# A change to a kernel

A Trainium2 kernel in Tile for eight cores. Each change is traced through the code before it is run; then its result is given, and at the end why.

## The inputs

From the reference program:

~~~python
D_MODEL = 1024
BATCH = 1
SEQ = 1024
DEPTH = 2
N_MIXERS = 2
N_HEADS = 16
HEAD_DIM = D_MODEL // N_HEADS
Q_BLOCK = 128
SSM_GROUP = 16
N_GROUPS = D_MODEL // SSM_GROUP
SSM_STATE = 64
D_FF = 4 * D_MODEL
DT_MIN = 0.001
DT_MAX = 0.1
EPS = 1e-6
N_ATTN_LAYERS = (DEPTH + 1) // 2
N_SSM_LAYERS = DEPTH // 2
kernel_name = "fox_s5_interleaved_hybrid"
_drawn_inputs = setup_float32
def setup_float32(seed: int = 0) -> dict:
    key = jax.random.key(0)
    ks = jax.random.split(key, 20)
    D, H, G, P, C = D_MODEL, N_HEADS, N_GROUPS, SSM_STATE, SSM_GROUP
    nA, nS = N_ATTN_LAYERS, N_SSM_LAYERS
    nrm = jax.random.normal
    x = nrm(ks[0], (BATCH, SEQ, D), jnp.float32)
    norm_mix_g = 1.0 + 0.02 * nrm(ks[1], (DEPTH, D), jnp.float32)
    norm_mlp_g = 1.0 + 0.02 * nrm(ks[2], (DEPTH, D), jnp.float32)
    attn_w_in = nrm(ks[3], (nA, D, 3 * D + H), jnp.float32) * D ** -0.5
    attn_b_f = jax.random.uniform(ks[4], (nA, H), jnp.float32, 1.0, 6.0)
    attn_q_g = 1.0 + 0.02 * nrm(ks[5], (nA, HEAD_DIM), jnp.float32)
    attn_k_g = 1.0 + 0.02 * nrm(ks[6], (nA, HEAD_DIM), jnp.float32)
    attn_w_out = nrm(ks[7], (nA, D, D), jnp.float32) * D ** -0.5
    ssm_w_in = nrm(ks[8], (nS, D, D), jnp.float32) * D ** -0.5
    ssm_a_re = -0.5 * (1.0 + 0.02 * nrm(ks[9], (nS, G, P), jnp.float32))
    ssm_a_im = jnp.broadcast_to(jnp.pi * jnp.arange(P, dtype=jnp.float32), (nS, G, P))
    ssm_b_re = nrm(ks[10], (nS, G, P, C), jnp.float32) * (2.0 * C) ** -0.5
    ssm_b_im = nrm(ks[11], (nS, G, P, C), jnp.float32) * (2.0 * C) ** -0.5
    ssm_c_re = nrm(ks[12], (nS, G, C, P), jnp.float32) * (2.0 * P) ** -0.5
    ssm_c_im = nrm(ks[13], (nS, G, C, P), jnp.float32) * (2.0 * P) ** -0.5
    ssm_log_dt = jax.random.uniform(ks[14], (nS, G), jnp.float32,
                                    math.log(DT_MIN), math.log(DT_MAX))
    ssm_d = nrm(ks[15], (nS, D), jnp.float32)
    ssm_w_glu = nrm(ks[16], (nS, D, 2 * D), jnp.float32) * D ** -0.5
    mlp_w1 = nrm(ks[17], (DEPTH, D, D_FF), jnp.float32) * D ** -0.5
    mlp_w2 = nrm(ks[18], (DEPTH, D_FF, D), jnp.float32) * D_FF ** -0.5
    return {"x": x, "norm_mix_g": norm_mix_g, "norm_mlp_g": norm_mlp_g,
            "attn_w_in": attn_w_in, "attn_b_f": attn_b_f, "attn_q_g": attn_q_g,
            "attn_k_g": attn_k_g, "attn_w_out": attn_w_out,
            "ssm_w_in": ssm_w_in, "ssm_a_re": ssm_a_re, "ssm_a_im": ssm_a_im,
            "ssm_b_re": ssm_b_re, "ssm_b_im": ssm_b_im, "ssm_c_re": ssm_c_re,
            "ssm_c_im": ssm_c_im, "ssm_log_dt": ssm_log_dt, "ssm_d": ssm_d,
            "ssm_w_glu": ssm_w_glu, "mlp_w1": mlp_w1, "mlp_w2": mlp_w2}
def setup_float32(seed=0):
    import zlib
    import numpy as np
    out = dict(_drawn_inputs(seed))
    spreads = {}
    factors = {'norm_mix_g': 4.603,
     'attn_q_g': 8.0,
     'attn_k_g': 8.0,
     'ssm_a_re': 64.0,
     'ssm_a_im': 27.104,
     'ssm_b_re': 35.448,
     'ssm_b_im': 38.448,
     'ssm_c_re': 37.176,
     'ssm_c_im': 39.352,
     'ssm_log_dt': 33.6,
     'norm_mlp_g': 6.731}
    for name, (base, spread) in spreads.items():
        noise = np.random.default_rng([zlib.crc32(name.encode()), seed]).standard_normal(out[name].shape)
        drawn = base * np.exp(spread * noise) if base else spread * noise
        out[name] = __import__('jax').numpy.asarray(drawn.astype(out[name].dtype))
    for name, factor in factors.items():
        out[name] = (out[name] * factor).astype(out[name].dtype)
    return out
def setup_inputs():
    return {k: jnp.asarray(v).astype(jnp.bfloat16) for k, v in setup_float32(0).items()}
~~~

## The kernel

This version passes the check below. Parts that the changes do not touch are left out, as marked.

~~~python
import math
import concourse.bass as bass
from concourse import mybir
from concourse.masks import make_identity
ALL = [list(range(8))]
F32 = mybir.dt.float32
BF = mybir.dt.bfloat16
FP16 = mybir.dt.float16
ACT = mybir.ActivationFunctionType
OP = mybir.AluOpType
AX = mybir.AxisListType
CORES = ("core_a", "core_b", "hbm")
PC = ((0, 1), (1, 1), (2, 2), (4, 2), (6, 2))
KP = [(q, k - k0) for q, (k0, n) in enumerate(PC) for k in range(k0, k0 + n)]
P = 128
D = 1024
S = 1024
KT = 8
HD = 64
L = 16
NCH = S // L
EPS = 1e-6
EARLY = 2
TWO_PI = 2.0 * math.pi
C1 = 6.28125
C2 = TWO_PI - 6.28125
MAGIC = 12582912.0
PI_CLAMP = 3.1415925
MASK = -1.0e30
# ... lines 30 to 43 left out
def kernel(tc, ins, outs):
    nc = tc.nc
    V, A, T, G = nc.vector, nc.scalar, nc.tensor, nc.gpsimd
    out = outs[0]
    from contextlib import ExitStack
    with ExitStack() as st:
        st.enter_context(tc.manual_schedule())
        cst = st.enter_context(tc.tile_pool(name="cst", bufs=1))
        wp = st.enter_context(tc.tile_pool(name="wp", bufs=1))
        wk = st.enter_context(tc.tile_pool(name="wk", bufs=2))
        big = st.enter_context(tc.tile_pool(name="big", bufs=1))
        at_st = ExitStack()
        at = at_st.enter_context(tc.tile_pool(name="at", bufs=1))
        ps_st = ExitStack()
        psp = ps_st.enter_context(tc.tile_pool(name="psp", bufs=2, space=bass.MemoryType.PSUM))
        prn = [0]
        def pr_at(b, dt=F32):
            return psp.tile([P, 512 if dt == F32 else 1024], dt, tag=f"p{b}", name="psr", bufs=1, offset=2048 * b)
        def pr(dt=F32):
            prn[0] += 1
            return pr_at((prn[0] - 1) % 8, dt)
        def pt2(dt=F32):
            return psp.tile([P, 1024 if dt == F32 else 2048], dt, tag="c", name="psc", offset=4096)
        def pta(dt=F32):
            return psp.tile([P, 512 if dt == F32 else 1024], dt, tag="a", name="psa", offset=0)
        def ptb(dt=F32):
            return psp.tile([P, 512 if dt == F32 else 1024], dt, tag="b", name="psb", offset=12288)
        idf = cst.tile([P, P], F32, name="idf")
        make_identity(nc, idf[:])
        idh = cst.tile([P, P], FP16, name="idh")
        V.tensor_copy(idh[:], idf[:])
        idb = cst.tile([P, P], BF, name="idb")
        V.tensor_copy(idb[:], idf[:])
        mhalf = cst.tile([P, 8], F32, name="mhalf")
        G.memset(mhalf[:], -0.5)
        wz = cst.tile([P, 512], BF, name="wz")
        G.memset(wz[:], 0.0)
        def warm(n, bank, cols=512):
            t = bank()
            for _ in range(n):
                T.matmul(t[:, 0:cols], lhsT=wz[:, 0:P], rhs=wz[:, 0:cols], start=True, stop=True)
        hT = [at.tile([P, 8, n, P], FP16, name=f"hT{q}") for q, (k0, n) in enumerate(PC)]
        ag_st = ExitStack()
        ccx = ag_st.enter_context(tc.collective(replica_groups=ALL, shared_outs=[h[:] for h in hT], sems=len(PC)))
        xo = big.tile([P, D], BF, name="xo", tag="res", bufs=3)
        nc.sync.dma_start(out=xo[:], in_=ins["x"][0])
        gg = cst.tile([32, P], BF, name="gg")
# ... lines 91 to 94 left out
        wq = at.tile([P, KT, 386], BF, name="wq")
        qkg = cst.tile([P, 2], BF, name="qkg")
        bfb = cst.tile([P, 2], BF, name="bfb")
        def wq_load(segs, h):
            for s in segs:
                nc.sync.dma_start(
                    out=wq[:, 4 * h:4 * h + 4, s * P:(s + 1) * P],
                    in_=win[:, 4 * h:4 * h + 4, bass.ds(pid * P + s * D, P)]
                )
# ... lines 104 to 108 left out
        def qk_small():
            with nc.allow_non_contiguous_dma(reason="small parameters"):
                nc.sync.dma_start(out=bfb[:], in_=ins["attn_b_f"][0].partition_broadcast(P))
                for hh in range(2):
                    nc.sync.dma_start(out=qkg[hh * 64:hh * 64 + 64, 0:1], in_=ins["attn_q_g"].rearrange("o d -> d o"))
                    nc.sync.dma_start(out=qkg[hh * 64:hh * 64 + 64, 1:2], in_=ins["attn_k_g"].rearrange("o d -> d o"))
        pa_ = cst.tile([P, 3, 4], BF, name="pa_")
        Bb = cst.tile([P, 2, 4, 16], BF, name="Bb")
        Cn = cst.tile([P, 2, 2, 64], BF, name="Cn")
        dv = cst.tile([P, 1], BF, name="dv")
        def load16(src, name, after=None):
            t = wp.tile([P, 8, D], BF, name=name, tag="w16", bufs=5)
            if after is not None:
                G.tensor_copy(t[0:1, 0, 0:1], after[0:1].rearrange("p a b c -> p (a b c)")[:, 0:1] if len(after.shape) == 4
                              else after[0:1, 0, 0:1])
            nc.sync.dma_start(out=t[:], in_=src)
            return t
        def rows(w):
            return w.rearrange("(k p) c -> p k c", p=P)
        def load_w1(l, after=None):
            t = wp.tile([P, KT, 512], BF, name=f"w1_{l}", tag="w1")
            if after is not None:
                G.tensor_copy(t[0:1, 0, 0:1], after[0:1, 0, 0:1])
            nc.sync.dma_start(out=t[:], in_=rows(ins["mlp_w1"][l]))
            return t
        w2v = [ins["mlp_w2"][l].rearrange("(r f p) c -> p f r c", p=P, f=4) for l in range(2)]
        def small_loads():
            with nc.allow_non_contiguous_dma(reason="small parameters"):
                nc.sync.dma_start(out=dv[:], in_=ins["ssm_d"].rearrange("o d -> d o"))
                for g2 in range(2):
# ... lines 139 to 141 left out
                    nc.sync.dma_start(out=pa_[hs, 2, :],
                                        in_=ins["ssm_log_dt"][0].rearrange("(q g) -> g q", g=2)[g2].partition_broadcast(64))
                    for ri, nm_ in enumerate(("ssm_b_re", "ssm_b_im")):
                        nc.sync.dma_start(out=Bb[hs, ri], in_=ins[nm_][0].rearrange("(q g) p c -> g p q c", g=2)[g2])
                for ri, nm_ in enumerate(("ssm_c_re", "ssm_c_im")):
                    for dup in range(2):
                        nc.sync.dma_start(out=Cn[:, ri, dup, :], in_=ins[nm_][0].rearrange("g c p -> (g c) p"))
        gall = cst.tile([P, 4, KT], F32, name="gall")
        gmf, glf = gall[:, 0:2, :], gall[:, 2:4, :]
        scv = cst.tile([P, 2], F32, name="scv")
        def rstd(ss, n, m, name):
            t = wk.tile([P, m], F32, name=name + "a", tag="rs_a%d" % m, bufs=4)
            G.tensor_scalar(out=t[:], in0=ss, scalar1=1.0 / n, scalar2=EPS, op0=OP.mult, op1=OP.add)
            r = wk.tile([P, m], F32, name=name + "b", tag="rs_b%d" % m, bufs=4)
            G.tensor_tensor(out=r[:], in0=t[:], in1=mhalf[:, 0:m], op=OP.pow)
            return r
# ... lines 158 to 162 left out
        dum = cst.tile([P, 2], F32, name="dum")
        A.activation(out=dum[:, 0:1], in_=mhalf[:, 0:1], func=ACT.Softplus)
        junk = wk.tile([P, D], BF, name="junk", bufs=1)
        ss0 = wk.tile([P, 1], F32, name="ss0")
        A.activation(out=junk[:], in_=xo[:], func=ACT.Square, accum_out=ss0[:])
        r0 = rstd(ss0[:], D, 1, "r0")
        xn = at.tile([P, D], FP16, name="xn")
        hq = []
# ... lines 171 to 173 left out
        for q, (k0, n) in enumerate(PC):
# ... lines 175 to 178 left out
            dst = at.tile([P, n, P], FP16, name=f"hq{q}")
            V.tensor_tensor(out=dst[:], in0=tp[:, 0:n * P].rearrange("p (k t) -> p k t", k=n),
                            in1=gmf[:, 0, k0:k0 + n].unsqueeze(2).to_broadcast([P, n, P]), op=OP.mult)
            hq.append(dst)
            if q == 1:
# ... lines 184 to 191 left out
        w03 = wp.tile([P, 8, D], BF, name="w2_0_3", tag="w16", bufs=5)
        w2[0].append(w03)
        for q in range(len(PC)):
            inc = ccx.remote_dma_broadcast_einops(hT[q][:], hq[q][:], remote_sem=ccx.sems[q],
                                                  repeat="R p k t -> S p R k t")
            ccx.wait_inc(ccx.sems[q], inc, acquire=[hT[q][:]])
        ag_st.close()
        one1 = cst.tile([P, 1], F32, name="one1")
        G.memset(one1[:], 1.0)
        tri = cst.tile([P, P], F32, name="tri")
# ... lines 202 to 204 left out
        ones = cst.tile([P, P], F32, name="ones")
        G.memset(ones[:], 1.0)
        mkq = cst.tile([P, P], BF, name="mkq")
# ... lines 208 to 210 left out
        qT = [at.tile([66, S], FP16, name="qT0"), at.tile([P, S], FP16, name="qT1")]
        kT = [at.tile([66, S], FP16, name="kT0"), at.tile([P, S], FP16, name="kT1")]
        AR = [slice(64, 66), slice(0, 2)]
        A0 = [slice(64, 65), slice(0, 1)]
        G.memset(qT[1][0:64, :], 0.0)
        G.memset(kT[1][0:64, :], 0.0)
        for hh in range(2):
            G.memset(qT[hh][AR[hh], :], 1.0)
            G.memset(qT[hh][A0[hh], :], 64.0)
        bm = cst.tile([P, 4, 32], F32, name="bm")
        G.memset(bm[:], 1.0)
# ... lines 222 to 226 left out
        NA = (L + 1) * 4
        NR = 4 * NCH
        io = cst.tile([P, L + 1], F32, name="io")
        G.iota(io[:], pattern=[[1, L + 1]], base=0, channel_multiplier=0, allow_small_or_imprecise_dtypes=True)
        ion = cst.tile([P, NCH], F32, name="ion")
        G.iota(ion[:], pattern=[[1, NCH]], base=0, channel_multiplier=0, allow_small_or_imprecise_dtypes=True)
        vv = at.tile([P, 8, 2, HD + 1], BF, name="vv")
        G.memset(vv[:, :, :, HD:HD + 1], 1.0)
        ka = at.tile([P, 8, 2, 2], FP16, name="ka")
        snd = big.tile([P, 8, P], BF, name="snd", tag="snd")
        fb = at.tile([P, 8, 2], F32, name="fb")
        V.tensor_scalar(out=scv[:, 0:1], in0=qkg[:, 0:1], scalar1=0.125, scalar2=None, op0=OP.mult)
        V.tensor_copy(scv[:, 1:2], qkg[:, 1:2])
        sc = {}
        def sm(name, n=4):
            sc[name] = cst.tile([P, n], F32, name="s_" + name)
            return sc[name][:]
        def tt(o, a, b, op):
            V.tensor_tensor(out=o, in0=a, in1=b, op=op)
        def ts(o, a, s1, op0, s2=None, op1=OP.bypass):
            if s2 is None:
                V.tensor_scalar(out=o, in0=a, scalar1=s1, scalar2=None, op0=op0)
            else:
                V.tensor_scalar(out=o, in0=a, scalar1=s1, scalar2=s2, op0=op0, op1=op1)
        def stt(o, a, s, b, op0, op1):
            V.scalar_tensor_tensor(out=o, in0=a, scalar=s, in1=b, op0=op0, op1=op1)
        def gtt(o, a, b, op):
            G.tensor_tensor(out=o, in0=a, in1=b, op=op)
        def gts(o, a, s1, op0, s2=None, op1=OP.bypass):
            if s2 is None:
                G.tensor_scalar(out=o, in0=a, scalar1=s1, scalar2=None, op0=op0)
            else:
                G.tensor_scalar(out=o, in0=a, scalar1=s1, scalar2=s2, op0=op0, op1=op1)
        def reduce_angle(o, a, tmp):
            gts(tmp, a, 1.0 / TWO_PI, OP.mult, MAGIC, OP.add)
            gts(tmp, tmp, -MAGIC, OP.add)
            gts(o, tmp, -C1, OP.mult)
            gtt(o, o, a, OP.add)
            gts(tmp, tmp, -C2, OP.mult)
            gtt(o, o, tmp, OP.add)
            gts(o, o, PI_CLAMP, OP.min, -PI_CLAMP, OP.max)
        ang = cst.tile([P, NA + NR], F32, name="ang")
        angt = cst.tile([P, NA + NR], F32, name="angt")
        angr = cst.tile([P, NA + NR], F32, name="angr")
        mg = cst.tile([P, L + 1, 4], F32, name="mg")
        rx = cst.tile([P, L + 1, 4], F32, name="rx")
        mone = cst.tile([P, 4], F32, name="mone")
        are, aim, ldt, dt = sm("are"), sm("aim"), sm("ldt"), sm("dt")
        xx, th, thr, tmp4, tnh, phi, phr = (sm(n_) for n_ in ("xx", "th", "thr", "tmp4", "tnh", "phi", "phr"))
        em1, mag, den, rden, t1, t2 = (sm(n_) for n_ in ("em1", "mag", "den", "rden", "t1", "t2"))
        def prep_a():
            G.memset(mone[:], -1.0)
            G.tensor_copy(are, pa_[:, 0, :])
            G.tensor_copy(aim, pa_[:, 1, :])
            A.activation(out=dt, in_=pa_[:, 2, :], func=ACT.Exp)
            gtt(t1, are, are, OP.mult)
            gtt(t2, aim, aim, OP.mult)
            gtt(den, t1, t2, OP.add)
            gtt(rden, den, mone[:], OP.pow)
            gtt(xx, dt, are, OP.mult)
            gtt(th, dt, aim, OP.mult)
            A.activation(out=tnh, in_=xx, func=ACT.Tanh, scale=0.5)
            gtt(rx[:], io[:].unsqueeze(2).to_broadcast([P, L + 1, 4]), xx.unsqueeze(1).to_broadcast([P, L + 1, 4]), OP.mult)
            A.activation(out=mg[:], in_=rx[:], func=ACT.Exp)
            reduce_angle(thr, th, tmp4)
            gts(phi, thr, float(L), OP.mult)
            reduce_angle(phr, phi, tmp4)
            gts(t1, tnh, -1.0, OP.mult, 1.0, OP.add)
            gtt(t2, t1, mone[:], OP.pow)
            gts(em1, tnh, 2.0, OP.mult)
            gtt(em1, em1, t2, OP.mult)
            gts(mag, em1, 1.0, OP.add)
            gtt(ang[:, 0:NA].rearrange("p (r q) -> p r q", q=4), io[:].unsqueeze(2).to_broadcast([P, L + 1, 4]),
                thr.unsqueeze(1).to_broadcast([P, L + 1, 4]), OP.mult)
            gtt(ang[:, NA:].rearrange("p (q n) -> p q n", q=4), phr.unsqueeze(2).to_broadcast([P, 4, NCH]),
                ion[:].unsqueeze(1).to_broadcast([P, 4, NCH]), OP.mult)
            reduce_angle(angr[:], ang[:], angt[:])
        qns = {}
        pqs = [None] * 8
        s4s, r4s = {}, {}
        def proj(i, k, n=384):
            q, kk = KP[k]
            T.matmul(pqs[i][:, 0:n], lhsT=hT[q][:, i, kk, :], rhs=wq[:, k, 0:n], start=k == 0, stop=k == KT - 1)
        def fbias(i):
            V.tensor_tensor(out=fb[:, i, :], in0=pqs[i][:, 384:386], in1=bfb[:], op=OP.add)
        def fmm():
            pf = pr_at(7)
            for i in range(6, 8):
                for k in range(KT):
                    T.matmul(pf[:, 2 * i:2 * i + 2], lhsT=hT[KP[k][0]][:, i, KP[k][1], :], rhs=wq[:, k, 384:386],
                             start=k == 0, stop=k == KT - 1)
            V.tensor_tensor(out=fb[:, 6:8, :], in0=pf[:, 12:16].rearrange("p (i h) -> p i h", h=2),
                            in1=bfb[:].unsqueeze(1).to_broadcast([P, 2, 2]), op=OP.add)
        def stats(i):
            sq = at.tile([P, 4, HD], F32, name="sq", bufs=2)
            A.activation(out=sq[:], in_=pqs[i][:, 0:256].rearrange("p (a d) -> p a d", a=4), func=ACT.Square)
            if i // 2 not in s4s:
                s4s[i // 2] = wk.tile([P, 2, 4], F32, name="s4", bufs=4)
            V.tensor_reduce(out=s4s[i // 2][:, i % 2], in_=sq[:], axis=AX.X, op=OP.add)
        def rqk(g):
            r4s[g] = rstd(s4s[g][:].rearrange("p a b -> p (a b)"), HD, 8, "rqk")
        def vcopy(i):
            A.copy(vv[:, i, :, 0:HD], pqs[i][:, 256:384].rearrange("p (a d) -> p a d", a=2))
        def norm(i):
            qn = at.tile([P, 4, HD], FP16, name="qn", bufs=4)
            qns[i] = qn
            V.tensor_tensor(out=qn[:], in0=pqs[i][:, 0:256].rearrange("p (a d) -> p a d", a=4),
                            in1=r4s[i // 2][:, 4 * (i % 2):4 * (i % 2) + 4].unsqueeze(2).to_broadcast([P, 4, HD]), op=OP.mult)
        def qkt(g):
            tsl = slice(2 * g * P, (2 * g + 2) * P)
            for a, dst in ((0, qT), (1, kT)):
                pk = pta(FP16) if g else pr_at(2 + a, FP16)
                for j in range(2):
                    T.transpose(pk[:, j * P:(j + 1) * P],
                                qns[2 * g + j][:, 2 * a:2 * a + 2, :].rearrange("p a d -> p (a d)"), idh[:])
                for hh in range(2):
                    rw = slice(64 * hh, 64 * hh + 64)
                    src = pk[rw, 0:256]
                    if a == 0:
                        V.tensor_scalar(out=dst[hh][rw, tsl], in0=src, scalar1=scv[rw, a:a + 1], scalar2=None,
                                        op0=OP.mult)
                    else:
                        A.activation(out=dst[hh][rw, tsl], in_=src, func=ACT.Copy, scale=scv[rw, a:a + 1])
        lf = at.tile([P, 2, 8], F32, name="lf")
        accp = at.tile([P, 2, 9], F32, name="accp")
        def gate1():
            A.activation(out=lf[:].rearrange("p h i -> p i h"), in_=fb[:], func=ACT.Softplus, scale=-1.0)
            V.memset(accp[:, :, 0:1], 0.0)
            for hh in range(2):
                V.tensor_tensor_scan(out=accp[:, hh, 1:9], data0=ones[:, 0:8], data1=lf[:, hh, :], initial=0.0,
                                     op0=OP.mult, op1=OP.add)
        def gate2():
            pc = pr_at(7)
            pcv = pc[:, 0:16].rearrange("p (h i) -> p h i", h=2)
            T.matmul(pcv, lhsT=tri[:], rhs=lf[:], start=True, stop=False)
            T.matmul(pcv, lhsT=ones[:], rhs=accp[:, :, 0:8], start=False, stop=True)
            pci = pc[:, 0:16].rearrange("p (h i) -> p i h", h=2)
            V.tensor_scalar(out=ka[:, :, :, 0], in0=pci, scalar1=1.0 / 64, scalar2=None, op0=OP.mult)
            V.scalar_tensor_tensor(out=ka[:, :, :, 1], in0=ka[:, :, :, 0], scalar=-64.0, in1=pci, op0=OP.mult,
                                   op1=OP.add)
        def gate3(i0, i1):
            pk = pr_at(7, FP16)
            for hh in range(2):
                for i in range(i0, i1):
                    T.transpose(pk[AR[hh], i * P:(i + 1) * P], ka[:, i, hh, :], idh[:])
            def out_(hh):
                A.copy(kT[hh][AR[hh], i0 * P:i1 * P], pk[AR[hh], i0 * P:i1 * P])
            return out_
        s1s, Ps, sums, pos = {}, {}, {}, {}
        ORDER = (0, 1, 2, 3, 7, 6, 5, 4)
        def scores(u):
            i, hh = ORDER[u // 2], u % 2
            sl = slice(i * P, (i + 1) * P)
            n = (i + 1) * P
            s1 = pr_at(2 + u) if u < 2 else pt2()
            for c0 in range(0, n, 512):
                c1 = min(n, c0 + 512)
                last = c1 == n
                T.matmul(s1[:, c0:c1], lhsT=qT[hh][:, sl], rhs=kT[hh][:, c0:c1], start=True, stop=not last)
                if last:
                    T.matmul(s1[:, n - P:n], lhsT=idb[:], rhs=mkq[:], start=False, stop=True)
            nm = wk.tile([P, 1], F32, name="nm", bufs=4)
            V.tensor_reduce(out=nm[:], in_=s1[:, 0:n], axis=AX.X, op=OP.max, negate=True)
            s1s[u] = (s1, nm, n)
        def expo(u):
            s1, nm, n = s1s.pop(u)
            Pm = at.tile([P, S], BF, name="Pm", bufs=3)
            A.activation(out=Pm[:, 0:n], in_=s1[:, 0:n], func=ACT.Exp, bias=nm[:])
            Ps[u] = Pm
        def ptrans(u):
            i, hh = ORDER[u // 2], u % 2
            tp = pta(BF)
            for j in range(i + 1):
                T.transpose(tp[:, j * P:(j + 1) * P], Ps[u][:, j * P:(j + 1) * P], idb[:])
            PT = at.tile([P, S], BF, name="PT", bufs=3)
            (V.tensor_copy if hh == 0 or u >= 13 else A.copy)(PT[:, 0:(i + 1) * P], tp[:, 0:(i + 1) * P])
            Ps[u] = PT
        def pv(u):
            i, hh = ORDER[u // 2], u % 2
            if hh == 0:
                pos[i] = ptb()
            po = pos[i]
            for j in range(i + 1):
                T.matmul(po[:, hh * 65:(hh + 1) * 65], lhsT=Ps[u][:, j * P:(j + 1) * P], rhs=vv[:, j, hh, :],
                         start=j == 0, stop=j == i)
            if hh == 1:
                pov = po[:, 0:130].rearrange("p (h d) -> p h d", h=2)
                rec = wk.tile([P, 2, 1], F32, name="rec")
                V.reciprocal(out=rec[:], in_=pov[:, :, HD:HD + 1])
                on = wk.tile([P, 2, HD], BF, name="on")
                V.tensor_tensor(out=on[:], in0=pov[:, :, 0:HD], in1=rec[:].to_broadcast([P, 2, HD]), op=OP.mult)
                sums[i] = on
        def otr(t):
            i = ORDER[t]
            pot = ptb(BF)
            T.transpose(pot[:, 0:P], sums[i][:].rearrange("p h d -> p (h d)"), idb[:])
            A.copy(snd[:, i, :], pot[:, 0:P])
        def step(s):
            if s < 16:
                scores(s)
            if 0 <= s - 2 < 16:
                ptrans(s - 2)
            if s < 16:
                expo(s)
            if 0 <= s - 3 < 16:
                pv(s - 3)
            if s >= 5 and s % 2 == 1 and (s - 5) // 2 < 8:
                otr((s - 5) // 2)
        def projq(q, tiles):
            for i in tiles:
                for k in range(PC[q][0], sum(PC[q])):
                    proj(i, k, 386 if i < 6 else 384)
        warm(4, pr)
        for i, b in enumerate((2, 3, 0, 1, 4, 5)):
            pqs[i] = pr_at(b)
        for q in range(4):
            projq(q, range(6))
        projq(4, (0, 1))
        stats(0)
        stats(1)
        rqk(0)
        projq(4, (2, 3))
        stats(2)
        stats(3)
        rqk(1)
        for i in range(4):
            fbias(i)
        projq(4, (4, 5))
        fmm()
        fbias(4)
        fbias(5)
        gate1()
        stats(4)
        stats(5)
        rqk(2)
        pqs[7] = pr_at(6)
        for q in range(3):
            projq(q, (7,))
        gate2()
        for q in range(3, 5):
            projq(q, (7,))
        vcopy(0)
        vcopy(1)
        A.activation(out=dum[:, 1:2], in_=one1[:], func=ACT.Exp)
        gate_a = gate3(0, 2)
        gate_a(0)
        gate_a(1)
        norm(0)
        norm(1)
        qkt(0)
        gate_b = gate3(2, 8)
        norm(2)
        norm(3)
        vcopy(2)
        vcopy(3)
        gate_b(0)
        step(0)
        qkt(1)
        gate_b(1)
        step(1)
        norm(4)
        norm(5)
        stats(7)
        pqs[6] = pr_at(7)
        for q in range(5):
            projq(q, (6,))
        vcopy(4)
        vcopy(5)
        vcopy(7)
        step(2)
        qkt(2)
        stats(6)
        rqk(3)
        vcopy(6)
        step(3)
        norm(6)
        norm(7)
        qkt(3)
        for s in range(4, 7):
            step(s)
        prep_a()
        for s in range(7, 20):
            step(s)
        def alltoall(dst, src, behind=None):
            with tc.collective(replica_groups=ALL, shared_outs=[dst], sems=1) as cc:
                (recv,) = cc.sems
                inc = cc.remote_dma_broadcast_einops(dst, src, remote_sem=recv, rearrange="R p S t -> S p R t")
                if behind:
                    behind()
                cc.wait_inc(recv, inc, acquire=[dst])
        def half(w, l, f, h, after):
            G.tensor_copy(w[0:1, 4 * h, 0:1], after)
            nc.sync.dma_start(out=w[:, 4 * h:4 * h + 4, :], in_=w2v[l][:, f, 4 * h:4 * h + 4, :])
        oT = big.tile([P, 8, P], BF, name="oT", tag="za")
        alltoall(oT[:], snd[:], lambda: half(w03, 0, 3, 0, idb[0:1, 0:1]))
        warm(4, pt2)
        ps_st.close()
        ps8 = st.enter_context(tc.tile_pool(name="ps8", bufs=8, space=bass.MemoryType.PSUM))
        def pb(dt=F32):
            return ps8.tile([P, 512 if dt == F32 else 1024], dt, tag="p", name="psb")
        at_st.close()
        sp = st.enter_context(tc.tile_pool(name="sp", bufs=1, reuse_waits="tile"))
        sn = sp.tile([P, NA + NR], F32, name="sn")
        cs = sp.tile([P, NA + NR], F32, name="cs")
        c1m = sp.tile([P, NA + NR], F32, name="c1m")
        A.activation(out=cs[:], in_=angr[:], func=ACT.Sin, scale=0.5)
        A.activation(out=sn[:], in_=angr[:], func=ACT.Sin)
        def tquarter(src, g, k0, n, name, pt):
            dst = big.tile([P, n, P], BF, name=name, tag=f"xT{k0}")
            tp = pt[:, 256:512].bitcast(BF)
            for k in range(n):
                c0 = (k0 + k) * P
                T.transpose(tp[:, k * P:(k + 1) * P], src[:, c0:c0 + P], idb[:])
            V.tensor_tensor(out=dst[:], in0=tp[:, 0:n * P].rearrange("p (k t) -> p k t", k=n),
                            in1=g[:, k0:k0 + n].unsqueeze(2).to_broadcast([P, n, P]), op=OP.mult)
            return dst
        def mlp(l, piece, xin, after_ag):
            np_ = len(PC)
            gat = [big.tile([P, 8, n, P], BF, name=f"gat{l}_{q}", tag=f"gat{q}") for q, (k0, n) in enumerate(PC)]
            accs, pts, xT = {}, {}, {}
            def mm(f, c, k):
                q, kk = KP[k]
                if (f, c) not in accs:
                    accs[f, c] = pb()
                T.matmul(accs[f, c][:], lhsT=w1[l][:, k, f * P:(f + 1) * P],
                         rhs=gat[q][:, 4 * c:4 * c + 4, kk, :], start=k == 0, stop=k == KT - 1)
            def tq(q):
                k0, n = PC[q]
                xT[q] = tquarter(xin, glf[:, l, :], k0, n, f"xT{l}_{q}", pts[q])
            with tc.collective(replica_groups=ALL, shared_outs=[g[:] for g in gat], sems=np_) as cc:
                for q in range(np_ + 1):
                    if q < np_:
                        pts[q] = piece(P * PC[q][0], P * PC[q][1])
                    if 1 <= q < np_:
                        tq(q - 1)
                def bcast(q):
                    inc = cc.remote_dma_broadcast_einops(gat[q][:], xT[q][:], remote_sem=cc.sems[q],
                                                         repeat="R p k t -> S p R k t")
                    cc.wait_inc(cc.sems[q], inc, acquire=[gat[q][:]])
# ... lines 566 to 572 left out
            junk = wk.tile([P, D], BF, name="junk", bufs=1)
            ss = wk.tile([P, 1], F32, name="ssm")
            A.activation(out=junk[:], in_=xin[:], func=ACT.Square, accum_out=ss[:])
            ms = wk.tile([P, 1], F32, name="msm")
            V.tensor_scalar(out=ms[:], in0=ss[:], scalar1=1.0 / D, scalar2=EPS, op0=OP.mult, op1=OP.add)
            r2 = wk.tile([P, 1], F32, name="r2m")
            V.reciprocal(out=r2[:], in_=ms[:])
# ... lines 580 to 585 left out
            aT = big.tile([P, 4, S], BF, name=f"aT{l}", tag="aT")
            aR = [big.tile([P, 8, P], BF, name=f"aR{l}_{f}", tag=f"aR{f}") for f in range(4)]
            for f in range(4):
                for c in range(2):
                    for k in range(4, 8):
                        mm(f, c, k)
                    rl = wk.tile([P, 512], BF, name="rl", bufs=4)
# ... lines 593 to 603 left out
        def mlp2(l, aR, ps, c0, c1, f):
            for rr in range(8):
                T.matmul(ps, lhsT=aR[f][:, rr, :], rhs=w2[l][f][:, rr, c0:c1],
                         start=f == 0 and rr == 0, stop=f == 3 and rr == 7)
        x2 = big.tile([P, D], BF, name="x2", tag="res", bufs=3)
        x3 = big.tile([P, D], BF, name="x3", tag="res", bufs=3)
        def piece0(c0, w_):
            cw = slice(c0, c0 + w_)
            pt = pb()
            for k in range(KT):
                T.matmul(pt[:, 0:w_], lhsT=oT[:, k, :], rhs=wo[:, k, cw], start=k == 0, stop=k == KT - 1)
            V.tensor_tensor(out=x2[:, cw], in0=pt[:, 0:w_], in1=xo[:, cw], op=OP.add)
            return pt
        nre, nim, sre, sim_ = sm("nre"), sm("nim"), sm("sre"), sm("sim")
        a1 = slice(4, 8)
        PW = sp.tile([P, 2, L + 1, 4], F32, name="PW")
        sB = sp.tile([P, 2, 4, 16], F32, name="sB")
        u1 = sp.tile([P, 4, 16], F32, name="u1")
        u2 = sp.tile([P, 4, 16], F32, name="u2")
        bc = lambda a: a.unsqueeze(2).to_broadcast([P, 4, 16])
        Zz = [sp.tile([P, L, 4, 32], BF, name=f"Zz{ri}") for ri in range(2)]
        Cw = [sp.tile([P, L, 4, 32], BF, name=f"Cw{ri}") for ri in range(2)]
        q1 = sp.tile([P, L, 4, 16], F32, name="q1", tag="q1")
        q2 = sp.tile([P, L, 4, 16], F32, name="q2", tag="q2")
        def cplx(dst, pw0, src, conj_sign):
            pw = lambda ri: PW[:, ri, pw0:pw0 + L, :].unsqueeze(3).to_broadcast([P, L, 4, 16])
            sb = lambda ri: src[:, ri].unsqueeze(1).to_broadcast([P, L, 4, 16])
            for ri in range(2):
                tt(q1[:], pw(0), sb(ri), OP.mult)
                tt(q2[:], pw(1), sb(1 - ri), OP.mult)
                for g2 in range(2):
                    hs = slice(g2 * 64, g2 * 64 + 64)
                    o = dst[ri][hs, :, :, g2 * 16:(g2 + 1) * 16].rearrange("p l q c -> p (l q) c")
                    i1 = q1[hs].rearrange("p l q c -> p (l q) c")
                    i2 = q2[hs].rearrange("p l q c -> p (l q) c")
                    if ri == 0:
                        tt(o, i1, i2, OP.subtract)
                    elif conj_sign > 0:
                        tt(o, i1, i2, OP.add)
                    else:
                        stt(o, i1, -1.0, i2, OP.mult, OP.subtract)
        def ssm_prep():
            stt(c1m[:], cs[:], -2.0, cs[:], OP.mult, OP.mult)
            ts(cs[:], c1m[:], 1.0, OP.add)
            tt(PW[:, 1], mg[:], sn[:, 0:NA].rearrange("p (r q) -> p r q", q=4), OP.mult)
            tt(nre, em1, cs[:, a1], OP.mult)
            tt(nim, mag, sn[:, a1], OP.mult)
            tt(PW[:, 0], mg[:], cs[:, 0:NA].rearrange("p (r q) -> p r q", q=4), OP.mult)
            tt(nre, nre, c1m[:, a1], OP.add)
            tt(t2, nim, aim, OP.mult)
            tt(t1, nre, are, OP.mult)
            tt(thr, nim, are, OP.mult)
            tt(phr, nre, aim, OP.mult)
            tt(t1, t1, t2, OP.add)
            tt(thr, thr, phr, OP.subtract)
            tt(sre, t1, rden, OP.mult)
# ... lines 660 to 664 left out
            tt(u2[:], bc(sim_), Bb[:, 0], OP.mult)
            tt(sB[:, 1], u1[:], u2[:], OP.add)
            for t in Zz + Cw:
                G.memset(t[:], 0.0)
            cplx(Zz, 0, sB, 1)
        wi = []
        def after0(gat):
            half(w03, 0, 3, 1, gat[4][0:1, 0, 0, 0:1])
            wi.append(wp.tile([P, 8, D], BF, name="wi", tag="w16", bufs=5))
            nc.sync.dma_start(out=wi[0][:, 0:4, :], in_=rows(ins["ssm_w_in"][0])[:, 0:4, :])
            ssm_prep()
# ... lines 676 to 679 left out
        Cp = sp.tile([P, 2, 4, 16], F32, name="Cp")
        Cz = sp.tile([P, 2, 4, 32], BF, name="Cz")
# ... lines 682 to 694 left out
        RC = cs[:, NA:]
        RS = sn[:, NA:]
        dec = sp.tile([P, 2, 4, NCH], F32, name="dec")
        V.tensor_copy(dec[:], mg[:, L, :].unsqueeze(1).unsqueeze(3).to_broadcast([P, 2, 4, NCH]))
        V.memset(dec[:, :, :, 0:1], 0.0)
        cplx(Cw, 1, Cp, -1)
        ZT = sp.tile([P, 2, L, P], BF, name="ZT")
        def ztr(ri):
            for b in range(2):
                tp = pb(BF)
                for j in range(8):
                    T.transpose(tp[:, j * P:(j + 1) * P], Zz[ri][:, b * 8 + j].rearrange("p q c -> p (q c)"), idb[:])
                (A.copy if b == 0 else V.tensor_copy)(ZT[:, ri, b * 8:(b + 1) * 8, :],
                                                      tp[:].rearrange("p (j m) -> p j m", j=8))
        x3T = []
# ... lines 710 to 713 left out
        def x3_quarter(q):
            cw = slice(q * 256, q * 256 + 256)
            V.scalar_tensor_tensor(out=x3[:, cw], in0=pm[q // 2][:, (q % 2) * 256:(q % 2) * 256 + 256],
                                   scalar=r20[:], in1=x2[:, cw], op0=OP.mult, op1=OP.add)
        def x3t(q):
            x3T.append(tquarter(x3, gmf[:, 1, :], 2 * q, 2, f"x3T{q}", pb()))
        def last0(c, r0, r1):
            for rr in range(r0, r1):
                T.matmul(pm[c][:], lhsT=aR0[3][:, rr, :], rhs=w2[0][3][:, rr, c * 512:(c + 1) * 512],
                         start=False, stop=rr == 7)
# ... lines 724 to 730 left out
        junk = wk.tile([P, D], BF, name="junk", bufs=1)
        ss3 = wk.tile([P, 2], F32, name="ss3")
        A.activation(out=junk[:, 0:512], in_=x3[:, 0:512], func=ACT.Square, accum_out=ss3[:, 0:1])
        x3_quarter(2)
        x3_quarter(3)
        A.activation(out=junk[:, 512:D], in_=x3[:, 512:D], func=ACT.Square, accum_out=ss3[:, 1:2])
        s3 = wk.tile([P, 1], F32, name="s3")
        G.tensor_tensor(out=s3[:], in0=ss3[:, 0:1], in1=ss3[:, 1:2], op=OP.add)
        r3 = rstd(s3[:], D, 1, "r3")
        dg = sp.tile([P, P], F32, name="dg")
        A.activation(out=dg[:], in_=idf[:], func=ACT.Copy, scale=r3[:])
        pu = [pb(), pb()]
        def umm(s_, k0, k1):
            for k in range(k0, k1):
                T.matmul(pu[s_ // 4][:, (s_ % 4) * P:(s_ % 4 + 1) * P], lhsT=wi[0][:, k, s_ * P:(s_ + 1) * P],
                         rhs=x3T[k // 2][:, k % 2, :], start=k == 0 and s_ % 4 == 0, stop=k == KT - 1,
                         skip_group_check=True)
        for s_ in range(4):
# ... lines 749 to 757 left out
        rb = sp.tile([P, P], F32, name="rb")
        A.copy(rb[:], prb[:, 0:P])
        for s_ in range(5, 8):
            umm(s_, 4, 8)
        us = big.tile([P, 8, P], BF, name="us", tag="snd")
        for s0, s1_ in ((0, 4), (4, 6), (6, 8)):
            V.tensor_tensor(out=us[:, s0:s1_, :],
                            in0=pu[s0 // 4][:, (s0 % 4) * P:(s0 % 4 + s1_ - s0) * P].rearrange("p (s t) -> p s t", t=P),
                            in1=rb[:].unsqueeze(1).to_broadcast([P, s1_ - s0, P]), op=OP.mult)
        ua = big.tile([P, 8, P], BF, name="ua", tag="rcv")
        alltoall(ua[:], us[:])
        ztr(0)
        ztr(1)
        KTp = sp.tile([P, L, P], BF, name="KTp")
        dvf = sp.tile([P, 1], F32, name="dvf")
        V.tensor_copy(dvf[:], dv[:])
        def taps(b):
            pk = pb()
            for j in range(4):
                for ri in range(2):
                    T.matmul(pk[:, j * P:(j + 1) * P], lhsT=Zz[ri][:, b * 4 + j].rearrange("p q c -> p (q c)"),
                             rhs=Cz[:, ri].rearrange("p q c -> p (q c)"), start=ri == 0, stop=ri == 1)
            return pk
        def taps_out(b, pk):
            tt(KTp[:, b * 4:(b + 1) * 4, :], pk[:].rearrange("p (j m) -> p j m", j=4),
               bmf.unsqueeze(1).to_broadcast([P, 4, P]), OP.mult)
            if b == 0:
                stt(KTp[:, 0, :], idf[:], dvf[:], KTp[:, 0, :], OP.mult, OP.add)
        for b in range(2):
            taps_out(b, taps(b))
        w2[1] = [load16(w2v[1][:, 0], "w2_1_0", after=ua)]
        w21 = wp.tile([P, 8, D], BF, name="w2_1_1", tag="w16", bufs=5)
# ... lines 790 to 793 left out
        Vs = sp.tile([P, 2, 4, NCH], F32, name="Vs", tag="q2")
        T1 = sp.tile([P, 2, 4 * NCH], F32, name="T1")
        T2 = sp.tile([P, 2, 4 * NCH], F32, name="T2")
        T3 = sp.tile([P, 2, 2, 2 * NCH], F32, name="T3")
        X = sp.tile([P, 2, 4, NCH + 1], BF, name="X")
        G.memset(X[:, :, :, 0:1], 0.0)
        py = [pb(), pb()]
        pyv = [t[:].rearrange("p (l n) -> p l n", l=L // 2) for t in py]
        def vmm(q):
            pv_ = pb()
            rows = slice(32 * q, 32 * q + 32)
            for ri in range(2):
                for r in range(L):
                    T.matmul(pv_[:, ri * NCH:(ri + 1) * NCH], lhsT=ZT[rows, ri, L - 1 - r, :], rhs=uv[rows, r, :],
                             start=r == 0, stop=r == L - 1, tile_position=(32 * q, 0))
            A.copy(Vs[:, :, q, :], pv_[:, 0:2 * NCH].rearrange("p (a n) -> p a n", a=2))
        def conv(t):
            for bk in range(2):
                lo, hi = max(t, 8 * bk), 8 * bk + 8
                if lo >= hi:
                    continue
                T.matmul(pyv[bk][:, lo - 8 * bk:hi - 8 * bk, :], lhsT=KTp[:, t, :], rhs=uv[:, lo - t:hi - t, :], start=t == 0, stop=False,
                         skip_group_check=True)
        def rotate(h):
# ... lines 818 to 820 left out
            a_, b_ = T1[:, :, hs], T2[:, :, hs]
            tt(a_, Vs[:, :, 2 * h:2 * h + 2, :].rearrange("p a q n -> p a (q n)"), rc.unsqueeze(1).to_broadcast([P, 2, H2]), OP.mult)
            tt(b_[:, 0], v(1), rs, OP.mult)
            tt(b_[:, 1], v(0), rs, OP.mult)
            tt(a_[:, 0], a_[:, 0], b_[:, 0], OP.add)
            tt(a_[:, 1], a_[:, 1], b_[:, 1], OP.subtract)
            for a in range(2):
                V.tensor_tensor_scan(out=T3[:, h, a], data0=dec[:, 0, 2 * h:2 * h + 2, :].rearrange("p q n -> p (q n)"),
                                     data1=a_[:, a], initial=0.0, op0=OP.mult, op1=OP.add)
            tt(a_, T3[:, h], rc.unsqueeze(1).to_broadcast([P, 2, H2]), OP.mult)
            tt(b_, T3[:, h], rs.unsqueeze(1).to_broadcast([P, 2, H2]), OP.mult)
            v4 = lambda t, a: t[:, a].rearrange("p (q n) -> p q n", q=2)
            tt(X[:, 0, 2 * h:2 * h + 2, 1:], v4(a_, 0), v4(b_, 1), OP.subtract)
            tt(X[:, 1, 2 * h:2 * h + 2, 1:], v4(a_, 1), v4(b_, 0), OP.add)
        def carry(h):
            for r in range(L):
                for ri in range(2):
                    for q in (2 * h, 2 * h + 1):
                        T.matmul(pyv[r // 8][32 * q:32 * q + 32, r % 8, :], lhsT=Cw[ri][:, r, q, :], rhs=X[:, ri, q, 0:NCH], start=False,
                                 stop=h == 1 and q == 3 and r % 8 == 7 and ri == 1, skip_group_check=True,
                                 tile_position=(0, 32 * q))
        vmm(0)
# ... lines 843 to 854 left out
        zs = big.tile([P, 8, P], BF, name="zs", tag="snd")
# ... lines 856 to 858 left out
        za = big.tile([P, 8, P], BF, name="za", tag="za")
# ... lines 860 to 862 left out
        x4 = big.tile([P, D], BF, name="x4", tag="res", bufs=3)
        sg = sp.tile([P, D], F32, name="sg", tag="q1")
        gv = sp.tile([P, D], BF, name="gv", tag="T1")
        def piece1(c0, w_):
            cw = slice(c0, c0 + w_)
            pgv = [pb(), pb()]
            for w__, o in ((wga, 0), (wgb, 1)):
                for k in range(KT):
                    T.matmul(pgv[o][:, 0:w_], lhsT=za[:, k, :], rhs=w__[:, k, cw], start=k == 0, stop=k == KT - 1)
            A.activation(out=sg[:, cw], in_=pgv[0][:, 0:w_], func=ACT.Sigmoid)
            tt(gv[:, cw], pgv[1][:, 0:w_], sg[:, cw], OP.mult)
            tt(x4[:, cw], gv[:, cw], x3[:, cw], OP.add)
            return pgv[1]
        PIECES = ((0, 256), (256, 256), (512, 256), (768, 128), (896, 128))
        def finish1(aR, r2):
            x5 = big.tile([P, D], BF, name="x5", tag="res", bufs=3)
            fin = [big.tile([P, 8, 256], BF, name=f"fin{c}", tag="aT" if c == 3 else f"gat{c + 2}") for c in range(4)]
# ... lines 880 to 883 left out
            for c, f in order:
                c0, w_ = PIECES[c]
                mlp2(1, aR, pms[c][:, 0:w_], c0, c0 + w_, f)
                if f == 3:
                    V.scalar_tensor_tensor(out=x5[:, c0:c0 + w_], in0=pms[c][:, 0:w_], scalar=r2[:],
                                           in1=x4[:, c0:c0 + w_], op0=OP.mult, op1=OP.add)
            with tc.collective(replica_groups=ALL, shared_outs=[f_[:] for f_ in fin], sems=len(PIECES)) as cc:
                for c, (c0, w_) in enumerate(PIECES):
                    inc = cc.remote_dma_broadcast_einops(dsts[c], x5[:, c0:c0 + w_], remote_sem=cc.sems[c],
                                                         repeat="R p f -> S p R f")
# ... lines 894 to 900 left out
        def after1(gat):
            w22 = load16(w2v[1][:, 2], "w2_1_2", after=gat[4])
            w23 = wp.tile([P, 8, D], BF, name="w2_1_3", tag="w16", bufs=5)
            w2[1].extend([w22, w23])
            def between(f, c, aT):
                if (f, c) in ((1, 0), (2, 0), (3, 0), (3, 1)):
                    h = 2 * (f - 1 + c)
                    V.tensor_copy(w23[0:1, h, 0:1], aT[0:1, f, c * 512:c * 512 + 1])
                    nc.sync.dma_start(out=w23[:, h:h + 2, :], in_=w2v[1][:, 3, h:h + 2, :])
            return between
# ... lines 911 to 913 left out
~~~

## The check

Each version is built for the chip and then run in the instruction-level simulator with its race detector on. The run must end, and the outputs must be finite and agree with the reference within bounds. A version can fail by a data race, a semaphore race, a deadlock, NaN or inf, wrong values, a read of memory that it has not written, or a refusal by the build. The simulator fills memory that was never written with NaN and refuses most reads of bytes that still belong to an earlier tile. Tile gives a tile its slot at its first write; tiles of one tag take their slots in the order in which the code first writes them, while other ready work may be reordered; a deadlock over slots is found when the kernel is built.

## Change 1, to the kernel above

~~~diff
--- before.py
+++ after.py
@@ -369,8 +369,8 @@
             for hh in range(2):
                 for i in range(i0, i1):
                     T.transpose(pk[AR[hh], i * P:(i + 1) * P], ka[:, i, hh, :], idh[:])
-            def out_(hh):
-                A.copy(kT[hh][AR[hh], i0 * P:i1 * P], pk[AR[hh], i0 * P:i1 * P])
+            def out_(hh, cp=A.copy):
+                cp(kT[hh][AR[hh], i0 * P:i1 * P], pk[AR[hh], i0 * P:i1 * P])
             return out_
         s1s, Ps, sums, pos = {}, {}, {}, {}
         ORDER = (0, 1, 2, 3, 7, 6, 5, 4)
@@ -481,29 +481,32 @@
         vcopy(3)
         gate_b(0)
         step(0)
+        gate_b(1, V.tensor_copy)
         qkt(1)
-        gate_b(1)
+        pqs[6] = pr_at(7)
+        for q in range(3):
+            projq(q, (6,))
         step(1)
+        for q in range(3, 5):
+            projq(q, (6,))
         norm(4)
         norm(5)
         stats(7)
-        pqs[6] = pr_at(7)
-        for q in range(5):
-            projq(q, (6,))
         vcopy(4)
         vcopy(5)
-        vcopy(7)
         step(2)
-        qkt(2)
         stats(6)
         rqk(3)
+        qkt(2)
+        step(3)
+        vcopy(7)
         vcopy(6)
-        step(3)
+        step(4)
         norm(6)
         norm(7)
+        step(5)
         qkt(3)
-        for s in range(4, 7):
-            step(s)
+        step(6)
         prep_a()
         for s in range(7, 20):
             step(s)
~~~

### Trace

1. The hunks, in diff order.
 - `out_` gains `cp=A.copy`: the copy from `pk` (bank 7) to `kT[hh]` can go to another engine.
 - `gate_b(1, V.tensor_copy)` moves ahead of `qkt(1)` and onto VectorE.
 - `pqs[6] = pr_at(7)` and its projections move earlier: q 0..2 before `step(1)`, q 3..4 after it.
 - `vcopy(7)` and `vcopy(6)` (readers of banks 6 and 7) move behind `step(3)`; `qkt(2)` (tag "a") goes behind `rqk(3)`.
 - `step(4)` now precedes `norm(6)` and `norm(7)`; `step(5)` precedes `qkt(3)`; `step(6)` follows it. Tags involved: "a", "b", "c", p6 and p7.

2. PSUM map, from `offset` divided by 2048. `pta` is at 0 with two slots: banks 0 and 1. `pt2` is at 4096 with two 4 KiB slots: banks 2-3 and 4-5. `ptb` is at 12288 with two slots: banks 6 and 7. `pr_at(b)` is bank b. The projections: `pqs[0..5]` are in banks 2, 3, 0, 1, 4, 5; `pqs[7] = pr_at(6)` is in bank 6; `pqs[6]` is in bank 7.

3. Is the new VectorE copy legal? It reads `pk[0:2, 256:1024]` in FP16 from PSUM and writes `kT[1][0:2, 256:1024]` in SBUF. VectorE may read PSUM in any dtype at an element-aligned address. Source and destination both start at partition 0, and the shapes are both 2 x 768. The bytes come from the transposes in `gate3(2, 8)`, issued before. The default argument keeps `gate_a(0)`, `gate_a(1)` and `gate_b(0)` on ScalarE. Closed.

4. Does the earlier `pqs[6]` overwrite the gates in bank 7? From `fmm()` on, tag p7 has one buffer, in the order `pf`, `pc`, `pk(0,2)`, `pk(2,8)`, `pqs[6]`. The last readers of `pk(2,8)` are `gate_b(0)` and `gate_b(1)`, and both stand before the first `proj(6, 0)`. Splitting the projection around `step(1)` leaves k = 0..3 and then k = 4..7: `start` at k = 0, `stop` at k = 7. `scores(1)` uses bank 3, so no other `start` falls in bank 7 between. Closed by `PC` and the bank numbers.

5. Does any attention step read q, k or v too early? `scores(1)` needs columns 0:128, from `qkt(0)`. `scores(4)` has i = ORDER[2] = 2 and needs columns up to 384, from `qkt(1)`; its gate rows are already copied. `scores(8)` has i = 7 and needs `qkt(3)`, which stands before `step(6)`. `pv(8)`, in step 11, is the first to need `vv[:, 6]` and `vv[:, 7]`. `norm(6)` needs `rqk(3)`, after `stats(7)` and `stats(6)`. All are ordered.

6. Tags "a" and "c" under the new order. `qkt(1)` takes banks 0 and 1 after the last reads of `pqs[2]` and `pqs[3]`: `norm(2)`, `norm(3)`, `vcopy(2)`, `vcopy(3)`, all earlier. `scores(2)` takes the first "c" slot; its banks 2-3 are freed by `expo(0)` and `expo(1)`. `scores(3)` takes banks 4-5, whose last readers `norm(4)`, `norm(5)`, `vcopy(4)`, `vcopy(5)` are earlier. `qkt(2)` takes tag "a" after `ptrans(0)`, and its copies follow directly. Nothing is held there.

7. Tag "b": when is its first tile written, and who holds the banks? `step(3)` runs `pv(0)`, since s - 3 = 0. There i = 0, hh = 0, so `pos[0] = ptb()` and the matmul `po[:, 0:65]` is the first write. Its slot is bank 6 or bank 7. Bank 6 holds `pqs[7]`, still to be read by `vcopy(7)` and `norm(7)`. Bank 7 holds `pqs[6]`, still to be read by `vcopy(6)` and `norm(6)`. So `pv(0)` on TensorE waits for `vcopy(7)` and `norm(7)`, or for the pair of tile 6.

8. How did the old order meet that wait? After `step(3)` came `norm(6)` and `norm(7)` at once. On VectorE, only the reduce of `scores(3)` from that step stood ahead of them; `ptrans(1)` copies on ScalarE because hh = 1 and u < 13. `scores(3)` and `ptrans(1)` precede `pv(0)` on TensorE. The `vcopy` calls stood before the step. VectorE therefore reached `norm(7)` without any result of `pv(0)`, and TensorE resumed. That wait was harmless.

9. The new order on the same queues. ScalarE: `expo(3)`, then `vcopy(7)` and `vcopy(6)`. Those need only `pqs` data, so that half of the release comes. VectorE behind `step(3)` has the VectorE work of `step(4)` first:
 - the reduce of `scores(4)`;
 - the `PT` copy of `ptrans(2)` (hh = 0, so VectorE);
 - `V.reciprocal(out=rec[:], in_=pov[:, :, HD:HD + 1])` and the multiply of `pv(1)`, as hh = 1 for u = 1;
 - only then `norm(6)` and `norm(7)`.

10. Can VectorE get through those? `scores(4)` and `ptrans(2)` sit behind `pv(0)` on TensorE; the Trainium skill's PSUM page says that matmuls start and complete in program order. Suppose even that TensorE issued those two ahead. The reciprocal still reads `po = pos[0]`, the very tile whose first write is `pv(0)`, and needs column 64 from it. So `pv(0)` waits for `norm(7)` (or `norm(6)`), which stands behind the reciprocal on VectorE, which waits for `pv(0)` and `pv(1)`. The same page describes the VectorE queue as strict FIFO, so hardware does not lift the norms over it. Choosing the other bank does not help, since both norms are behind the reciprocal. The cycle closes.

11. Could Tile's ordering at build break it? Only by placing `norm(6)` or `norm(7)` ahead of `step(4)`'s VectorE work. The inputs of both are ready by then. The kernel enters `tc.manual_schedule()`, which reads as keeping the written order per engine, and the old placement was compatible with that order throughout. Should ready work be lifted nonetheless, steps 3 to 6 leave nothing else wrong. This is the remaining doubt.

12. The other moves, briefly. `qn` has four buffers: `norm(6)` needs the slot of `qn` 2, freed by `qkt(1)`. `nm` has four: `scores(4)` needs `expo(0)`. `Pm` and `PT` have three: the fourth `Pm` needs `ptrans(0)`, and the fourth `PT` needs `pv(0)`. The collective of `hT` is closed before this region and the others come later; the lines left out of `mlp`, `ssm_prep` and others do not bear on this region.

13. Weighing. The operands, the data order and the p7 reuse close. The one fault is the slot cycle: `pv(0)` in `step(3)` needs a bank of tag "b", both still owed to `norm(6)` and `norm(7)`, and these now stand behind `step(4)`, whose reciprocal needs `pv(0)`. With the written order kept, this is certain whichever slot is given, and it should be met as a deadlock at build, before any value is computed. The forecast is a deadlock, with a pass possible only if the builder lifts the norms.

Verdict before the run: it deadlocks (chance of passing: 14 in 100).

### Result

The version deadlocked.

~~~text
concourse.bass_interp.DeadlockException: Deadlock detected!
Tile psb_570 (needed by I-571, InstMatmult from kernel.py::410) is waiting for a slot of tag 'b' of pool 'psp' (bufs=2); live tiles on the bytes of that tag's free slots: psr_429, psr_505.
If tiles on the same bytes must be live at the same time, give one of them other bytes, for example with offset= or a larger ring window.
Core 0, ins I-575, InstMatmult from kernel.py::385 deadlocked waiting for instruction I-571, InstMatmult from kernel.py::410 to start in instruction I-575
Core 0, ins I-576, InstMatmult from kernel.py::387 deadlocked waiting for instruction I-575, InstMatmult from kernel.py::385 to start in instruction I-576
Core 0, ins I-578, InstTensorReduce from kernel.py::389 deadlocked waiting for instruction I-575, InstMatmult from kernel.py::385 to complete in instruction I-578
Core 0, ins I-578, InstTensorReduce from kernel.py::389 deadlocked waiting for instruction I-576, InstMatmult from kernel.py::387 to complete in instruction I-578
Core 0, ins I-580, InstMatmult from kernel.py::400 deadlocked waiting for instruction I-576, InstMatmult from kernel.py::387 to start in instruction I-580
Core 0, ins I-581, InstMatmult from kernel.py::400 deadlocked waiting for instruction I-580, InstMatmult from kernel.py::400 to start in instruction I-581
Core 0, ins I-583, InstTensorCopy from kernel.py::402 deadlocked waiting for instruction I-580, InstMatmult from kernel.py::400 to complete in instruction I-583
Core 0, ins I-583, InstTensorCopy from kernel.py::402 deadlocked waiting for instruction I-581, InstMatmult from kernel.py::400 to complete in instruction I-583
Core 0, ins I-583, InstTensorCopy from kernel.py::402 deadlocked waiting for instruction I-578, InstTensorReduce from kernel.py::389 to start in instruction I-583
Core 0, ins I-585, InstActivation from kernel.py::394 deadlocked waiting for instruction I-578, InstTensorReduce from /
~~~

## Trying a fix

Steps 7 to 10 found it: `psb_570` is `pos[0]`, I-571 the matmul of `pv(0)`, and `psr_429` and `psr_505` are `pqs[7]` and `pqs[6]`; I-575 is `scores(4)`. Both norms must stand before `step(4)` on VectorE.

~~~diff
--- before.py
+++ after.py
@@ -502,7 +502,7 @@
         vcopy(7)
         vcopy(6)
-        step(4)
         norm(6)
         norm(7)
+        step(4)
         step(5)
         qkt(3)
~~~

With the norms directly after `vcopy(6)`, VectorE meets only the reduce of `scores(3)` from that step, which needs nothing of `pv(0)`. Both banks of tag "b" then come free. `qn` slots were freed by `qkt(1)`. The late `vcopy` calls write other columns of `vv` than `pv(0)` reads, and the printed list shows neither stuck. No buffer is added. A small risk remains of a later fault that the deadlock hid. Chance of passing: 90 in 100.

The patched version passed the check.

The run confirms that placing the two norms ahead of `step(4)` removes the deadlock; the patched version was not run on a chip. It cures the fault and gives up only the placement of the norms behind `step(4)`. "Both norms must stand before `step(4)`" is too strong: `pv(0)` needs one bank, so `vcopy(7)` with `norm(7)` ahead suffices for it. Moving `norm(7)` alone was not run.

## Why change 1 failed

Tile gives a tile its slot at its first write, which is settled for Tile, and here the slot's bytes are shared with other tags. The readers that free those bytes may not wait, through queue order, on that write. Before the change, `norm(6)` and `norm(7)` followed `step(3)` directly. The change put both behind `step(4)`, whose first VectorE instruction, the reduce I-578, waits for I-575, and queue order on TensorE holds I-575 behind I-571. The build stops while the instructions are being ordered, so no program exists and nothing reaches a chip.

The trace in hindsight. The forecast was right. Steps 7, 9 and 10 decided it and hold. Step 11 rested on a guess about `manual_schedule()`; the result settles that the builder did not lift a norm past the blocked work in this case. The printed message breaks off before the norms or the reciprocal, so that last link comes from the code. The trace named no second fault, and the pass of the patched version supports its closing of the data order and the bank 7 reuse.

To carry over. When a change moves the last readers of a tile whose bytes another tag's slots share, check that the waiting tile can still get at least one slot whose readers do not stand, on their engines' queues, behind work that waits, by data or by queue order, for that tile's first write.
